# A change to a kernel

A Trainium2 kernel in raw Bass. Each change is traced through the code before it is run; then its result is given, and at the end why.

## The inputs

From the reference program:

~~~python
D_MODEL = 2048
BATCH = 1
SEQ = 256
DEPTH = 2
MEM_TOKENS = 256
EPS = 1e-6
ROPE_THETA = 10000.0
Q_BLOCK = 128
MLA_HEADS = D_MODEL // 256
QK_NOPE_DIM = 128
QK_ROPE_DIM = 64
QK_HEAD_DIM = QK_NOPE_DIM + QK_ROPE_DIM
V_HEAD_DIM = 128
Q_LORA_RANK = D_MODEL // 4
KV_LORA_RANK = D_MODEL // 8
MLA_WIDTH = MLA_HEADS * V_HEAD_DIM
CONV_WIDTH = D_MODEL // 4
CONV_K = 3
MEM_HEADS = 4
MEM_HEAD_DIM = D_MODEL // 16
MEM_WIDTH = MEM_HEADS * MEM_HEAD_DIM
MIX_WIDTH = MLA_WIDTH + CONV_WIDTH + MEM_WIDTH
IN_SPLITS = (Q_LORA_RANK, KV_LORA_RANK, QK_ROPE_DIM, CONV_WIDTH, CONV_WIDTH, CONV_WIDTH, MEM_WIDTH, MIX_WIDTH)
IN_COLS = Q_LORA_RANK + KV_LORA_RANK + QK_ROPE_DIM + 3 * CONV_WIDTH + MEM_WIDTH + MIX_WIDTH
DEPTH_2 = 1
GRID_W = 64
CTX_LEN = 256
N_MIXERS = 3
N_MOD = 6
MLP_HIDDEN = 4 * D_MODEL
NORM_EPS = 1e-6
FNET_GROUPS = 8
FNET_GROUP_DIM = D_MODEL // FNET_GROUPS
HGRN_EXPAND = 128
HGRN_HEADS = D_MODEL // HGRN_EXPAND
HGRN_DK = HGRN_EXPAND
HGRN_CHUNK = 16
def setup_inputs(seed=0):
    out = dict(first_inputs(seed))
    for name, value in second_inputs(seed + 1).items():
        if name != "x":
            out[name + "_2"] = value
    return out
def setup_inputs(seed=0):
    import zlib
    import numpy as np
    out = dict(_drawn_inputs(seed))
    spreads = {}
    factors = {'q_norm_g': 8.0, 'kv_norm_g': 8.0, 'mem_norm_g': 8.0, 'b_mod_2': 6.4, 'norm_g_2': 4.31}
    for name, (base, spread) in spreads.items():
        noise = np.random.default_rng([zlib.crc32(name.encode()), seed]).standard_normal(out[name].shape)
        drawn = base * np.exp(spread * noise) if base else spread * noise
        out[name] = __import__('jax').numpy.asarray(drawn.astype(out[name].dtype))
    for name, factor in factors.items():
        out[name] = (out[name] * factor).astype(out[name].dtype)
    return out
~~~

## The kernel

This version passes the check below. Parts that the changes do not touch are left out, as marked.

~~~python
from contextlib import ExitStack
import concourse.bass as bass
from concourse import mybir
F32 = mybir.dt.float32
F32R = mybir.dt.float32r
I32 = mybir.dt.int32
BF16 = mybir.dt.bfloat16
ALU = mybir.AluOpType
ACT = mybir.ActivationFunctionType
AX_X = mybir.AxisListType.X
P = 128
D = 2048
SEQ = 256
MT = SEQ // P
KT = D // P
DEPTH = 2
HEADS, NOPE, ROPE, VD = 8, 128, 64, 128
QHEAD = NOPE + ROPE
QL, KVL = 512, 256
QLT, KVT = QL // P, KVL // P
CW = 512
CT = CW // P
MH = 4
EPS = 1e-6
NMOD = 6
MODCOLS = NMOD * D
C_Q = 0
C_KV = C_Q + QL
C_GB = C_KV + KVL + ROPE
C_GC = C_GB + CW
C_XIN = C_GC + CW
C_QM = C_XIN + CW
C_GATE = C_QM + MH * P
UNITW = 2048
RAW = 4
HIR = 4
AHEAD = 3
GROUPS = (
# ... lines 39 to 44 left out
NG = len(GROUPS)
UNIT_AT = [sum(g[3] for g in GROUPS[:i]) for i in range(NG + 1)]
LU = UNIT_AT[-1]
LH = 2 * LU
H_AT = [2 * u for u in UNIT_AT]
G_OF = {name: i for i, name in reversed(list(enumerate(g[0] for g in GROUPS)))}
ENDED = {H_AT[g + 1]: g for g in range(NG)}
MK_END = H_AT[1] - 2
assert LU % RAW == 0 and LH % HIR == 0 and NG % 2 == 1
FN_H = DEPTH * LH
ML_H = FN_H + 32
END_H = ML_H + 4 * 64
def acc_of(g):
    return (g + 1) % 2
def group_of(s):
    return max(g for g in range(NG) if H_AT[g] <= s)
ACT_READS = [g for g in range(NG) if GROUPS[g][1] != "FP"]
DVE_READS = [g for g in range(NG) if GROUPS[g][0] in ("mem", "uq", "wo") or GROUPS[g][1] == "FP"]
PAIRED = [g for g in range(NG) if GROUPS[g][1] == "FP"]
def act_reads(l, g):
    return l * len(ACT_READS) + sum(r <= g for r in ACT_READS)
def dve_reads(l, g):
    return l * len(DVE_READS) + sum(r <= g for r in DVE_READS)
ACT0, DVE0 = act_reads(DEPTH - 1, NG - 1), dve_reads(DEPTH - 1, NG - 1)
DVE1 = DVE0 + 4
BY_TOKEN = (FN_H - 8, ML_H - 8, END_H - 8)
def free_after(step):
    late = any(s + 4 <= step < s + 8 for s in BY_TOKEN)
    return step - (2 if late else 1) * HIR + 1
def stage_end(step):
    return min(s + 8 for s in BY_TOKEN if step < s + 8)
GATE_PART = (2, 0, 1, 3)
QK_AT = [59 + 3 * h for h in range(HEADS)] + [84 + 3 * h for h in range(MH)]
NH = HEADS + MH
PT_LAG, PV_LAG = 4, 6
NORM_LAG, T_LAG, HI_LAG, KPE_LAG = 2, 4, 5, 6
C_CONV = 2 * KT + QLT + KVT
G_CONST = C_CONV + 3 * CT + 10
X_SQ_AT = (6, 2)
X_N_AT = (9, 5)
X_T_AT = (11, 9)
LAT_AT = (H_AT[G_OF["qlat"] + 1], H_AT[G_OF["kvlat"] + 1])
MSQ_AT = (0, 1, 2, 3)
MSUM_AT, MROW_AT = 5, 8
MEM_AT = {f: 4 * (f // 4 - 1) + f % 4 // 2 for f in range(4, KT)}
MEM_HEAD = {f: LH - 10 + 2 * f for f in range(4)}
MOD_PASS = ((0, 4, 0), (2 * D, 2, 64), (3 * D, 4, 96), (5 * D, 2, 160))
MOD_UNITS = 192
MRING = 3
MOD_LEAD = 4
M3_BUSY = {q + PV_LAG for q in QK_AT}
HEAVY = ({21, 24, 26, 28, 30, 31, 32, 33, 39, 40, 41, 42, 44, 46, 48, 49, 51, 52, 54, 55, 56, 63} | set(range(64, 69)) | {72, 77, 84, 91, 98, 119, 126, 133}
         | {e + i for e in (88, 96, 104, 112) for i in range(2)} | {120, 128, 136})
def mod_slots():
    for l in range(DEPTH):
        for s in range(LH):
            if (18 <= s < 139 and s not in HEAVY or l and s in (3, 6, 7)) and l * LH + s < BY_TOKEN[0] - 3:
                yield l * LH + s
    for s in range(1, 22):
        if s % 8:
            yield FN_H + s
    for q in range(2):
        for s in range(64):
            if s % 8 in (2, 3, 5, 6) and (q or s > 8):
                yield ML_H + 64 * q + s
def may_sum(step):
    if step < FN_H:
        s = step % LH
        return 18 <= s < LH - 1 and s not in M3_BUSY and s - 1 not in M3_BUSY and step < BY_TOKEN[0] - 1
    if step < ML_H:
        return step < BY_TOKEN[1] - 1
    return 37 <= (step - ML_H) % 64 <= 44
MOD_LAST = [p[2] for p in MOD_PASS[1:]] + [MOD_UNITS]
def pass_of(j):
    return max(c for c, p in enumerate(MOD_PASS) if p[2] <= j)
def mod_plan():
    units, sums, free = {}, {}, -1
    for step in mod_slots():
        if len(units) == MOD_UNITS or step <= free:
            continue
        units[step] = len(units)
        if len(units) in MOD_LAST:
            free = step + 2
            while not may_sum(free):
                free += 1
            sums[free] = MOD_LAST.index(len(units))
    return units, sums
MOD_AT, MOD_SUM = mod_plan()
assert len(MOD_AT) == MOD_UNITS and len(MOD_SUM) == len(MOD_PASS)
MOD_END = {c: step for step, c in MOD_SUM.items()}
CV_AT = 6
GATE_ROW = (114, 116, 118, 121)
assert MOD_END[1] < LH + GATE_ROW[0] and MOD_END[2] < BY_TOKEN[1]
PI = 3.1415925
INV_TURN = 0.15915494309189535
ROUNDER = 12582912.0
TURN_PARTS = (6.28125, 0.001934051513671875, 1.255422830581665e-06, 2.430840251310684e-10)
def half_of(step):
    if step >= FN_H:
        return 1024
    g = GROUPS[group_of(step % LH)]
    return g[2] * g[4] // 2
def build_program(nc, x, memt, positions, small, w_in, w_uq, w_ukv, w_mk, w_mv, w_o, post_g,
                  consts, rope_c, dft, cvec, bmod, ng2, w_mod, w_fnet, w_mlp_in, w_mlp_out, out):
    scratch = nc.dram_tensor("mod_rows", [2 * KT, P], F32).ap()
    ctx = ExitStack()
    with ctx:
        origin = nc.sbuf_base + (-nc.sbuf_base) % 64
        def at(name, shape, kb, dt=F32):
            return nc.alloc_sbuf_tensor_at(name, shape, dt, offset=origin + int(kb * 1024))
        def sem(name):
            return ctx.enter_context(nc.semaphore(name))
        H = at("H", [P, 2, KT, SEQ], 0, F32R)
        Y = at("Y", [P, 2, KT, SEQ], 32, F32R)
        Hhi, Hlo, Yhi, Ylo = H[:, 0], H[:, 1], Y[:, 0], Y[:, 1]
# ... lines 160 to 162 left out
        X = at("X", [P, MT, D], 112)
        A = 128
# ... lines 165 to 170 left out
        U = at("U", [P, CT, SEQ + 2], A + 6)
# ... lines 172 to 175 left out
        O = at("O", [P, KT, SEQ], A + 12)
# ... lines 177 to 188 left out
        V = at("V", [P, MT, HEADS * VD], A + 42)
# ... lines 190 to 203 left out
        AB = at("AB", [P, KT, SEQ], 32)
# ... lines 205 to 211 left out
        vtmp = at("vtmp", [P, 4, SEQ], A + 36)
# ... lines 213 to 223 left out
        modT = at("modT", [P, NMOD * KT], m + 0.8125)
        ngs = at("ngs", [P, 4 * KT], m + 1.1875)
        R = at("R", [P, 2 * KT], m + 1.4375)
        A1 = at("A1", [P, KT], m + 1.5625)
        S1 = at("S1", [P, KT], m + 1.625)
        A2 = at("A2", [P, KT], m + 1.6875)
# ... lines 230 to 232 left out
        SS, MS, RS = 0, 4, 8
        LS, LM, LR = 12, 16, 20
        NM, RSUM, RINV = 24, 28, 32
        OM, OR = 46, 48
        POW, EPSC, MX = 50, 52, 54
        PS, PN, XP, XN = 64, 5, 80, 3
        cvx = at("cvx", [P, 96], m + 2.34375)
        assert origin + (m + 2.71875) * 1024 <= nc.sbuf_top
        banks = ctx.enter_context(nc.psum_tensor("banks", [P, 8, 512], F32))
        flat_banks = banks.rearrange("p b n -> p (b n)")
        acc = [flat_banks[:, 1024 * i:1024 * (i + 1)] for i in range(2)]
        M = [banks[:, 4 + i, :] for i in range(4)]
        pair = [flat_banks[:, 1024 * i:1024 * (i + 1)] for i in range(4)]
        MODCOL = 480
        def bank(g):
            return banks[:, g, :]
# ... lines 249 to 251 left out
        acc_act, acc_dve = sem("acc_act"), sem("acc_dve")
# ... lines 253 to 262 left out
        LN = ("ss", "rstd", "norm", "T", "hi", "lo")
# ... lines 264 to 268 left out
        g_tanh, y_val, y_hi, y_lo = map(sem, ("g_tanh", "y_val", "y_hi", "y_lo"))
        row_sq, o_ms, o_rstd, x_new, x_ms = map(sem, ("row_sq", "o_ms", "o_rstd", "x_new", "x_ms"))
        mod_in = [sem(f"mod_in{i}") for i in range(MRING)]
        mod_used, mod_T, mod_out = map(sem, ("mod_used", "mod_T", "mod_out"))
        r_ready, r_T, rows_ready, rows_out = map(sem, ("r_ready", "r_T", "rows_ready", "rows_out"))
        row_in = [sem(f"row_in{i}") for i in range(2)]
        token_done, row_out, x_part = map(sem, ("token_done", "row_out", "x_part"))
        csx_ready, ab_ps, ab_out, ab_val, f_ps, f_pq, f_mix, f_hi, f_lo = map(sem, (
            "csx_ready", "ab_ps", "ab_out", "ab_val", "f_ps", "f_pq", "f_mix", "f_hi", "f_lo"))
        x2_xn, x2_T, x2_val, x2_hi, x2_lo = map(sem, ("x2_xn", "x2_T", "x2_val", "x2_hi", "x2_lo"))
        x_copied, x_sum, conv_in, conv_out = map(sem, ("x_copied", "x_sum", "conv_in", "conv_out"))
        sel_set, cv_T, cv_ready = sem("sel_set"), sem("cv_T"), sem("cv_ready")
        first_hi, first_lo, mem_first = sem("first_hi"), sem("first_lo"), sem("mem_first")
        m_cross, m_pre, m_sq, m_hi, m_lo = map(sem, ("m_cross", "m_pre", "m_sq", "m_hi", "m_lo"))
        fin_step, stored = sem("fin_step"), sem("stored")
        def flat(ap):
            return ap.rearrange("p h n -> p (h n)")
        def load_unit(sp, u, dst, src):
            if u >= RAW:
                sp.wait_ge(half_used, 2 * (u - RAW) + 2)
            sp.dma_start(dst, src).then_inc(raw_in[u % RAW], 16)
        def loaded(step):
            u = step // 2
            return (first_in, 16) if step == 0 else (raw_in[u % RAW], 16 * (u // RAW + 1))
        def weight_rows(w, k0, nk, c0, n):
            return w[k0 * P:(k0 + nk) * P, c0:c0 + n].rearrange("(k p) n -> p k n", p=P)
        def slot(u, nk, n):
            return raw[u % RAW][:, 0:nk * n].rearrange("p (k n) -> p k n", k=nk)
        def hi_part(step, n):
            for i, s in enumerate(BY_TOKEN):
                if s <= step < s + 4:
                    return early[i][:, step - s, 0:n]
            return whi[step % HIR][:, 0:n]
        def split_hi(act, step):
            u, n = step // 2, half_of(step)
            arrived, n_in = loaded(step)
            act.wait_ge(arrived, n_in)
            if step >= HIR:
                act.wait_ge(half_used, free_after(step))
            nc.scalar.activation(hi_part(step, n), raw[u % RAW][:, (step % 2) * n:(step % 2) * n + n],
                                 ACT.Copy).then_inc(hi_ready, 1)
        def split_lo(dve, step):
            u, n = step // 2, half_of(step)
            dve.wait_ge(hi_ready, step + 1)
            part = slice((step % 2) * n, (step % 2) * n + n)
            nc.vector.tensor_tensor(wlo[u % RAW][:, part], raw[u % RAW][:, part],
                                    hi_part(step, n).bitcast(F32), ALU.subtract).then_inc(lo_ready, 1)
        def mm(o, a, b, start, stop):
            return nc.tensor.matmul(o, a, b, start=start, stop=stop, skip_group_check=True)
        def halves(step, width, nk):
            n = nk * width
            hi = hi_part(step, n).rearrange("p (k n) -> p k n", n=width)
            lo = wlo[step // 2 % RAW][:, (step % 2) * n:(step % 2) * n + n].rearrange("p (k n) -> p k n", n=width)
            return hi, lo
        def fm_half(step, ps, act_in, cols, k0, nk, first, last, width, only=None):
            hi, lo = halves(step, width, nk)
            ah, al = act_in
            for kk in only or range(nk):
                k = k0 + kk
                for t, col in enumerate(cols):
                    o = ps[:, t * SEQ:(t + 1) * SEQ]
                    mm(o, col(hi[:, kk, :]), ah[:, k, :], first and kk == 0 and t % 2 == 0, False)
                    mm(o, col(hi[:, kk, :]), al[:, k, :], False, False)
                    w = mm(o, col(lo[:, kk, :]), ah[:, k, :], False, last and kk == nk - 1)
            return w
        def tm_half(step, ps, act_in, k0, nk, first, last, width, tokens=range(MT)):
            hi, lo = halves(step, width, nk)
            ah, al = act_in
            for kk in range(nk):
                k = k0 + kk
                for t in tokens:
                    o = ps[:, t * 512:t * 512 + width]
                    tok = slice(t * P, (t + 1) * P)
                    mm(o, ah[:, k, tok], hi[:, kk, :], first and kk == 0, False)
                    mm(o, ah[:, k, tok], lo[:, kk, :], False, False)
                    w = mm(o, al[:, k, tok], hi[:, kk, :], False, last and kk == nk - 1)
            return w
        def paired(l, g):
            return l * len(PAIRED) + PAIRED.index(g) + 1
        def fp_half(step, ps, k0, nk, first, last):
            hi, lo = halves(step, 256, nk)
            for kk in range(nk):
                k = k0 + kk
                for t in range(2):
                    cols = slice(t * P, (t + 1) * P)
                    mm(ps[:, 512 * t:512 * t + 512], hi[:, kk, cols], H[:, :, k, :], first and kk == 0, False)
                    w = mm(ps[:, 512 * t:512 * t + SEQ], lo[:, kk, cols], Hhi[:, k, :], False, last and kk == nk - 1)
            return w
        def pair_half(step, b0, k0, nk, first, last):
            hi, lo = halves(step, 512, nk)
            for kk in range(nk):
                k = k0 + kk
                for t in range(4):
                    cols = slice(t * P, (t + 1) * P)
                    mm(banks[:, b0 + t, :], hi[:, kk, cols], H[:, :, k, :], first and kk == 0, False)
                    w = mm(banks[:, b0 + t, 0:SEQ], lo[:, kk, cols], Hhi[:, k, :], False, last and kk == nk - 1)
            return w
        def ukv_half(step, ps, k, first, last):
            hi, lo = halves(step, 512, 1)
            fm_half(step, ps, (kvh, kvl), [lambda w: w[:, 0:NOPE], lambda w: w[:, 256:256 + NOPE]], k, 1, first, last, 512)
            def vcols(w):
                return w[:, 0, :].rearrange("p (h c) -> p h c", h=2)[:, :, NOPE:NOPE + VD]
            for t in range(MT):
                o = ps[:, 512 + t * SEQ:512 + (t + 1) * SEQ].rearrange("p (h c) -> p h c", h=2)
                tok = slice(t * P, (t + 1) * P)
                mm(o, kvh[:, k, tok], vcols(hi), first and t == 0, False)
                mm(o, kvh[:, k, tok], vcols(lo), False, False)
                w = mm(o, kvl[:, k, tok], vcols(hi), False, last)
            return w
        def latent_tile(w, k):
            return M[2 * w + k // 2][:, k % 2 * SEQ:(k % 2 + 1) * SEQ]
        def x2_place(f):
            return bank(4 + f // 2 % 4)[:, f % 2 * SEQ:(f % 2 + 1) * SEQ]
        four = [lambda w, t=t: w[:, t * P:(t + 1) * P] for t in range(4)]
        def mem_tile(l, f):
            return memx[:, f, :] if l == 0 else memr[:, f // 4 % 2, f % 4, :]
        def mod(i):
            return modT[:, i * KT:(i + 1) * KT]
        def ng(i):
            return ngs[:, i * KT:(i + 1) * KT]
        block = ctx.enter_context(nc.Block())
        @block.sync
        def _(sp):
            mem_w = (w_mk, w_mv)
            def load_mods(step):
                for s in (step, step + 1):
                    if s in MOD_AT:
                        j = MOD_AT[s]
                        if j >= MRING:
                            sp.wait_ge(mod_used, j - MRING + 1)
                        col, groups, j0 = MOD_PASS[pass_of(j)]
                        n, k = P // groups, (j - j0) * (P // groups)
                        sp.dma_start(modw[j % MRING][:, :], w_mod[k:k + n, col:col + 1024 * groups].rearrange(
                            "n (e c) -> n e c", e=groups)).then_inc(mod_in[j % MRING], 16)
            def load_mem(b):
                sp.dma_start(memr[:, b % 2, :, :], memt[4 * b:4 * b + 4].rearrange("k p n -> p k n")).then_inc(memr_in[b % 2], 16)
            def load_memx(b):
                sp.dma_start(memx[:, 4 * b:4 * b + 4, :], memt[4 * b:4 * b + 4].rearrange("k p n -> p k n")).then_inc(mem_in[b], 16)
# ... lines 407 to 410 left out
            for l in range(DEPTH):
# ... lines 412 to 414 left out
                for g, (name, kind, width, units, nk) in enumerate(GROUPS):
                    for i in range(units):
                        at_unit = UNIT_AT[g] + i
                        u = l * LU + at_unit
                        if kind == "MEM":
# ... lines 420 to 423 left out
                            if l == 0 and i == 3:
# ... lines 425 to 427 left out
                                sp.dma_start(pos[:, :], positions.partition_broadcast(P)).then_inc(rope_in, 16)
                                sp.dma_start(modT[:, :], bmod).then_inc(vec_in, 16)
                                sp.dma_start(ngs[:, :], ng2).then_inc(vec_in, 16)
                            if l == 0 and i == 4:
# ... lines 432 to 486 left out
            def power(m0, r0, done, n=1):
                nc.gpsimd.tensor_tensor(sc[:, r0:r0 + n], sc[:, m0:m0 + n], sc[:, POW:POW + n], ALU.pow).then_inc(done, 1)
            def rstd(s0, m0, r0, done):
                nc.gpsimd.tensor_tensor(sc[:, m0:m0 + 2], sc[:, s0:s0 + 2], sc[:, EPSC:EPSC + 2], ALU.add).then_inc(pool_step, 1)
                pool.wait_ge(pool_step, next(n_rstd))
                power(m0, r0, done, 2)
# ... lines 493 to 512 left out
        def _(act):
            def square(t, n):
                nc.scalar.activation(junk[:, :], X[:, t, :], ACT.Square, scale=D ** -0.5,
                                     accum_out=sc[:, SS + 2 + t:SS + 3 + t]).then_inc(sq_step, 1)
                act.wait_ge(sq_step, n)
            def row_square(tile, n, t):
                q = junk[:, t * 512 + 1024 * (n % 2):(t + 1) * 512 + 1024 * (n % 2)]
                nc.scalar.activation(q, tile, ACT.Square, scale=D ** -0.5,
                                     accum_out=sc[:, PS + PN * t + n:PS + PN * t + n + 1]).then_inc(row_sq, 1)
            def row_squares(tiles, n):
                for t in range(MT):
                    row_square(tiles[t], n, t)
            def x_squares(stage, t):
                for c in range(2):
                    act.wait_ge(x_new, 2 + 4 * stage + 2 * t + c + 1)
                    nc.scalar.activation(junk[:, 1024 * c:1024 * (c + 1)], X[:, t, 1024 * c:1024 * (c + 1)], ACT.Square, scale=D ** -0.5,
                                         accum_out=sc[:, XP + XN * t + c:XP + XN * t + c + 1]).then_inc(x_part, 1)
                act.wait_ge(x_part, 4 * stage + 2 * t + 2)
            def token_end(stage, t):
                if t == 0:
                    act.wait_ge(token_done, stage + 1)
                else:
                    act.wait_ge(half_used, BY_TOKEN[stage] + 8)
            def round_mem(l, f):
                if l == 0:
                    act.wait_ge(mem_first if f < 2 else mem_in[f // 4], 16)
                else:
                    act.wait_ge(memr_in[f // 4 % 2], 16 * (f // 8 + 1))
                if f >= 8:
                    act.wait_ge(half_used, l * LH + 4 * (f // 4 - 2) + 3 + f % 4 // 2)
                nc.scalar.activation(memh[:, f % 8, :], mem_tile(l, f), ACT.Copy,
                                     scale=gs[:, KT + f:KT + f + 1]).then_inc(mem_hi, 1)
# ... lines 545 to 558 left out
            def write_row(i):
                act.wait_ge(rows_ready, i + 1)
                act.dma_start(scratch[i * KT:(i + 1) * KT, :], rows[i][:, :]).then_inc(rows_out, 16)
            def spread_row(i):
                part = scratch[i * KT:(i + 1) * KT, :]
                act.wait_ge(rows_out, 16 * i + 16)
                act.dma_start(rowb[:, :], part.rearrange("k p -> (k p)").partition_broadcast(P)).then_inc(row_in[i], 16)
            def rotary_hi(l, i):
                act.wait_ge(rope_out, l * 5 + i + 1)
                if i == 0:
                    nc.scalar.activation(krh[:, :], kr[:, :], ACT.Copy).then_inc(rope_hi, 1)
                else:
                    nc.scalar.activation(qr[0:64, 2 * i - 2, :], qpe[0:64, i - 1, :], ACT.Copy)
                    nc.scalar.activation(qr[64:128, 2 * i - 1, :], qpe[64:128, i - 1, :], ACT.Copy).then_inc(rope_hi, 1)
# ... lines 573 to 625 left out
            def latent_hi(l, w, nt):
                hi = (qlh, kvh)[w]
                for k in range(nt):
                    if k % 2 == 0:
                        act.wait_ge(lat[w]["T"], l * nt // 2 + k // 2 + 1)
                    r = (QLT if w else 0) + k
                    nc.scalar.activation(hi[:, k, :], latent_tile(w, k), ACT.Copy, scale=gs[:, 2 * KT + r:2 * KT + r + 1]).then_inc(lat[w]["hi"], 1)
            for l in range(DEPTH):
                base = l * LH
                for s in range(LH):
# ... lines 636 to 689 left out
                    if X_T_AT[l] <= s < X_T_AT[l] + KT // 2:
                        for f in (2 * (s - X_T_AT[l]), 2 * (s - X_T_AT[l]) + 1):
                            act.wait_ge(x_T, l * KT + f + 1)
                            nc.scalar.activation(Hhi[:, f, :], M[f % 4][:, 0:SEQ], ACT.Copy,
                                                 scale=gs[:, f:f + 1]).then_inc(x_hi, 1)
                    for w, nt in ((0, QLT), (1, KVT)):
                        if s == LAT_AT[w] + NORM_LAG:
# ... lines 697 to 714 left out
                    for i in range(8):
                        g = G_OF["gate"] + i
                        if s == H_AT[g + 1] + 1:
                            act.wait_ge(acc_dve, dve_reads(l, g))
                            nc.scalar.activation(xhalf[acc_of(g)][:, :, :], gate[:, i % 2 * 2:i % 2 * 2 + 2, :], ACT.Tanh, scale=0.5).then_inc(g_tanh, 1)
                    for i in range(4):
                        if s == H_AT[G_OF["gate"] + 2 * i + 2] + 2:
# ... lines 722 to 745 left out
            for g in range(KT // 2 + 2):
# ... lines 747 to 751 left out
                if g >= 2:
                    act.wait_ge(f_mix, g - 1)
                    nc.scalar.activation(Hhi[:, 2 * g - 4:2 * g - 2, :], mix[:, g % 2, :, :], ACT.Copy).then_inc(f_hi, 1)
            for s in range(32):
                if FN_H + s + AHEAD < ML_H:
                    split_hi(act, FN_H + s + AHEAD)
                if s and s % 8 == 0:
                    n = s // 8 - 1
                    act.wait_ge(half_used, FN_H + s)
                    row_squares([acc[n % 2][:, t * 512:(t + 1) * 512] for t in range(MT)], n)
                    act.wait_ge(row_sq, 2 * (4 * DEPTH + n) + 2)
                    act.sem_inc(acc_act, 1)
            for t in range(MT):
                token_end(1, t)
                row_square(acc[1][:, t * 512:(t + 1) * 512], 3, t)
                if t:
                    split_hi(act, ML_H)
                    split_hi(act, ML_H + 1)
                x_squares(1, t)
            act.wait_ge(row_sq, 2 * 4 * (DEPTH + 1))
            act.sem_inc(acc_act, 1)
            def x2_value(p):
                act.wait_ge(x2_T, p + 1)
                if p >= 2:
                    act.wait_ge(x2_lo, p - 1)
                for f in (2 * p, 2 * p + 1):
                    nc.scalar.activation(vtmp[:, f % 4, :], x2_place(f), ACT.Identity, scale=A2[:, f:f + 1],
                                         bias=modT[:, 3 * KT + f:3 * KT + f + 1]).then_inc(x2_val, 1)
            def x2_round(p):
                act.wait_ge(x2_val, 2 * p + 2)
                nc.scalar.activation(Hhi[:, 2 * p:2 * p + 2, :], vtmp[:, 2 * p % 4:2 * p % 4 + 2, :], ACT.Copy).then_inc(x2_hi, 1)
            for p in range(AHEAD):
                x2_value(p)
                if p == 1:
                    split_hi(act, ML_H + 2)
                x2_round(p)
            def whole_squares(j):
                act.wait_ge(acc_dve, DVE1 + 12 + j + 1)
                row_squares([otok[:, t, j * 512:(j + 1) * 512] for t in range(MT)], j)
            for q in range(4):
                base = ML_H + 64 * q
                for s in range(64):
                    more = q == 0 and s + AHEAD < KT // 2
                    if more:
# ... lines 796 to 800 left out
                    if s in (8, 16, 24, 32):
                        j = s // 8 - 1
                        act.wait_ge(half_used, base + s)
                        nc.scalar.activation(cross[:, :, :], banks[:, 4 * (j % 2):4 * (j % 2) + 4, SEQ:], ACT.Copy).then_inc(m_cross, 1)
                        act.wait_ge(m_sq, 4 * q + j + 1)
                        nc.scalar.activation(Yhi[:, 4 * j:4 * j + 4, :], sqr[:, :, :], ACT.Copy).then_inc(m_hi, 1)
# ... lines 807 to 818 left out
        def _(dve):
            def tt(o, a, b, op):
                return nc.vector.tensor_tensor(o, a, b, op)
            def step(ins, n):
                ins.then_inc(rope_step, 1)
                dve.wait_ge(rope_step, n)
            n_rope = 5 + len(TURN_PARTS)
            def angles():
                dve.wait_ge(rope_in, 32)
                step(nc.vector.tensor_copy(ang[:, 1, :], pos[:, :]), 1)
                step(nc.vector.tensor_scalar(sinT[:, :], ang[:, 1, :], ropev[:, 0:1], None, ALU.mult), 2)
                step(nc.vector.tensor_scalar(cosT[:, :], sinT[:, :], INV_TURN, ROUNDER, ALU.mult, ALU.add), 3)
                step(nc.vector.tensor_scalar(cosT[:, :], cosT[:, :], ROUNDER, None, ALU.subtract), 4)
                for i, part in enumerate(TURN_PARTS):
                    step(nc.vector.scalar_tensor_tensor(sinT[:, :], cosT[:, :], -part, sinT[:, :], ALU.mult, ALU.add), 5 + i)
                step(nc.vector.tensor_scalar(ang[:, 0, :], sinT[:, :], -PI, PI, ALU.max, ALU.min), n_rope)
                nc.vector.tensor_scalar(ang[:, 1, :], ang[:, 0, :], 0.5, None, ALU.mult).then_inc(ang_ready, 1)
            def mem_rest(l, f):
                dve.wait_ge(mem_hi, l * KT + f + 1)
                nc.vector.scalar_tensor_tensor(meml[:, f % 8, :], mem_tile(l, f), gs[:, KT + f:KT + f + 1],
                                               memh[:, f % 8, :].bitcast(F32), ALU.mult, ALU.subtract).then_inc(mem_lo, 1)
            def residual(n):
                for t in range(MT):
                    nc.vector.scalar_tensor_tensor(X[:, t, :], otok[:, t, :], sc[:, OR + t:OR + t + 1], X[:, t, :],
                                                   ALU.mult, ALU.add).then_inc(x_new, 1)
                dve.wait_ge(x_new, 2 * n + 2)
            def token_residual(stage, t, a, gain):
                dve.wait_ge(row_sq, 2 * (4 * (DEPTH + stage) - 1) + t + 1)
                nc.vector.tensor_reduce(sc[:, OM + t:OM + t + 1], sc[:, PS + PN * t:PS + PN * t + PN], AX_X, ALU.add).then_inc(o_ms, 1)
                tt(otok[:, t, 1536:], a[:, t * 512:(t + 1) * 512], gain[:, 1536:], ALU.mult).then_inc(row_out, 1)
                dve.wait_ge(row_out, 2 * stage + t + 1)
                dve.wait_ge(o_rstd, DEPTH - 1 + 2 * stage + t + 1)
                for c in (slice(0, D // 2), slice(D // 2, D)):
                    nc.vector.scalar_tensor_tensor(X[:, t, c], otok[:, t, c], sc[:, OR + t:OR + t + 1], X[:, t, c],
                                                   ALU.mult, ALU.add).then_inc(x_new, 1)
            def token_norm(stage, t):
                dve.wait_ge(x_part, 4 * stage + 2 * t + 2)
                nc.vector.tensor_reduce(sc[:, MS + 2 + t:MS + 3 + t], sc[:, XP + XN * t:XP + XN * t + XN], AX_X, ALU.add).then_inc(x_ms, 1)
                dve.wait_ge(x_rstd, DEPTH + 2 * stage + t + 1)
            def scaled_rows(a, gain, n, squared):
                for t in range(MT):
                    dve.wait_ge(row_sq, squared + t + 1)
                    w = tt(otok[:, t, n * 512:(n + 1) * 512], a[:, t * 512:(t + 1) * 512], gain[:, n * 512:(n + 1) * 512], ALU.mult)
                return w
            def row_sums():
                return nc.vector.tensor_reduce(sc[:, OM:OM + 2], sc[:, PS:PS + MT * PN].rearrange("p (t n) -> p t n", t=MT), AX_X, ALU.add)
            def mod_unit(at_step):
# ... lines 866 to 873 left out
                if j == j0:
                    if c:
                        dve.wait_ge(mod_T, c)
                    nc.vector.tensor_scalar(modacc[:, :], modw[j % MRING][:, :], co, None, ALU.mult).then_inc(mod_used, 1)
                else:
                    dve.wait_ge(mod_used, j)
                    nc.vector.scalar_tensor_tensor(modacc[:, :], modw[j % MRING][:, :], co, modacc[:, :],
                                                   ALU.mult, ALU.add).then_inc(mod_used, 1)
            def mod_added(at_step):
                if at_step - 1 in MOD_SUM:
                    c = MOD_SUM[at_step - 1]
                    col, groups, _ = MOD_PASS[c]
                    dve.wait_ge(mod_T, c + 1)
                    cols = modT[:, col // P:col // P + 8 * groups].rearrange("p (e t) -> p e t", e=groups)
                    tt(cols, M[3][:, MODCOL:MODCOL + 8 * groups].rearrange("p (t e) -> p e t", e=groups), cols, ALU.add).then_inc(mod_out, 1)
            def mod_step(at_step):
                if at_step in MOD_AT:
                    mod_unit(at_step)
# ... lines 892 to 901 left out
            def wo_ended(l, i):
                dve.wait_ge(post_in, 16 * l + 16)
                scaled_rows(acc[acc_of(G_OF["wo"] + i)], post, i, 2 * (4 * l + i)).then_inc(acc_dve, 1)
# ... lines 905 to 925 left out
            def halves_of(g):
                return acc[acc_of(g)].rearrange("p (t e n) -> p t e n", t=2, e=2)[:, :, 0, :]
            def rotary_lo(l, i):
                dve.wait_ge(rope_hi, l * 5 + i + 1)
                if i == 0:
                    w = tt(krl[:, :], kr[:, :], krh[:, :].bitcast(F32), ALU.subtract)
                else:
                    tt(qr[64:128, 2 * i - 2, :], qpe[0:64, i - 1, :], qr[0:64, 2 * i - 2, :].bitcast(F32), ALU.subtract)
                    w = tt(qr[0:64, 2 * i - 1, :], qpe[64:128, i - 1, :], qr[64:128, 2 * i - 1, :].bitcast(F32), ALU.subtract)
                w.then_inc(rope_lo, 1)
# ... lines 936 to 980 left out
            def latent_rest(l, w, nt):
                lo, hi = ((qll, qlh), (kvl, kvh))[w]
                for k in range(nt):
                    if k % 2 == 0:
                        dve.wait_ge(lat[w]["hi"], l * nt + k + 2)
                    r = (QLT if w else 0) + k
                    i = nc.vector.scalar_tensor_tensor(lo[:, k, :], latent_tile(w, k), gs[:, 2 * KT + r:2 * KT + r + 1],
                                                       hi[:, k, :].bitcast(F32), ALU.mult, ALU.subtract)
                i.then_inc(lat[w]["lo"], 1)
            def rotary_keys(l):
                dve.wait_ge(swap_in, 5 * l + 1)
                tt(kr[:, :], M[0][:, 0:SEQ], cosT[:, :], ALU.mult)
                tt(swap[:, :], swap[:, :], sinT[:, :], ALU.mult).then_inc(rope_prod, 1)
                dve.wait_ge(rope_prod, 5 * l + 1)
                tt(kr[:, :], kr[:, :], swap[:, :], ALU.add).then_inc(rope_out, 1)
                dve.wait_ge(rope_out, 5 * l + 1)
            for l in range(DEPTH):
                base = l * LH
                for s in range(LH):
# ... lines 1000 to 1060 left out
                    if l == 0 and s == MSUM_AT:
                        dve.wait_ge(mem_sum, 1)
                        nc.vector.tensor_scalar(sc[:, SS:SS + 2], M[0][:, 0:2], 1.0 / D, None, ALU.mult).then_inc(mem_ss, 1)
                    if l == 0 and s == MROW_AT - 1:
                        dve.wait_ge(mem_rstd, 1)
# ... lines 1066 to 1074 left out
                    for t in range(MT):
                        if s == X_N_AT[l] + t:
                            dve.wait_ge(x_rstd, l + 1)
                            nc.vector.tensor_scalar(xn[:, t, :], X[:, t, :], sc[:, RS + 2 + t:RS + 3 + t], None, ALU.mult).then_inc(x_xn, 1)
                    if X_T_AT[l] <= s < X_T_AT[l] + KT // 2:
                        for f in (2 * (s - X_T_AT[l]), 2 * (s - X_T_AT[l]) + 1):
                            dve.wait_ge(x_hi, l * KT + f + 1)
                            nc.vector.scalar_tensor_tensor(Hlo[:, f, :], M[f % 4][:, 0:SEQ], gs[:, f:f + 1],
                                                           Hhi[:, f, :].bitcast(F32), ALU.mult, ALU.subtract).then_inc(x_lo, 1)
                    mod_step(base + s)
                    for w, nt in ((0, QLT), (1, KVT)):
# ... lines 1086 to 1113 left out
            for t in range(MT):
                token_residual(0, t, acc[acc_of(NG - 1)], post)
                token_norm(0, t)
                nc.vector.tensor_scalar(csx[:, t, :], cs[:, t, :], sc[:, RS + 2 + t:RS + 3 + t], None, ALU.mult).then_inc(csx_ready, 1)
            dve.wait_ge(row_out, 2)
            dve.sem_inc(acc_dve, 1)
# ... lines 1120 to 1124 left out
            for g in range(KT // 2 + 2):
                if g >= 2:
                    dve.wait_ge(f_hi, g - 1)
                    tt(Hlo[:, 2 * g - 4:2 * g - 2, :], mix[:, g % 2, :, :], Hhi[:, 2 * g - 4:2 * g - 2, :].bitcast(F32),
                       ALU.subtract).then_inc(f_lo, 1)
                if g < KT // 2:
                    if g >= 2:
# ... lines 1132 to 1140 left out
                if FN_H + s + AHEAD < ML_H:
                    split_lo(dve, FN_H + s + AHEAD)
                mod_step(FN_H + s)
                if s and s % 8 == 0:
                    i = s // 8 - 1
                    if i == 0:
                        dve.wait_ge(row_in[0], 16)
                    scaled_rows(acc[i % 2], rowb, i, 2 * (4 * DEPTH + i)).then_inc(acc_dve, 1)
            dve.wait_ge(mod_out, 3)
            nc.vector.scalar_tensor_tensor(A2[:, :], mod(4), 1.0, ng(2), ALU.add, ALU.mult)
            dve.wait_ge(acc_dve, DVE0 + 3)
            for t in range(MT):
                token_residual(1, t, acc[1], rowb)
                if t:
                    split_lo(dve, ML_H)
                token_norm(1, t)
                for c in (slice(0, D // 2), slice(D // 2, D)):
                    nc.vector.tensor_scalar(xn[:, t, c], X[:, t, c], sc[:, RS + 2 + t:RS + 3 + t], None, ALU.mult).then_inc(x2_xn, 1)
            dve.wait_ge(row_out, 4)
            dve.sem_inc(acc_dve, 1)
            def x2_rest(p):
                dve.wait_ge(x2_hi, p + 1)
                tt(Hlo[:, 2 * p:2 * p + 2, :], vtmp[:, 2 * p % 4:2 * p % 4 + 2, :], Hhi[:, 2 * p:2 * p + 2, :].bitcast(F32),
                   ALU.subtract).then_inc(x2_lo, 1)
            for p in range(AHEAD):
                x2_rest(p)
                if p < 2:
                    split_lo(dve, ML_H + 1 + p)
            def final_gain(j):
                if j == 0:
                    dve.wait_ge(row_in[1], 16)
                dve.wait_ge(acc_dve, DVE1 + 12 + j + 1)
                for t in range(MT):
                    c = slice(j * 512, (j + 1) * 512)
                    w = tt(fin[:, t, c], otok[:, t, c], rowb[:, c], ALU.mult)
                w.then_inc(fin_step, 1)
            for q in range(4):
                base = ML_H + 64 * q
                for s in range(65 if q < 3 else 64):
                    if s < 64:
# ... lines 1181 to 1192 left out
                    if s in (8, 16, 24, 32):
                        j = s // 8 - 1
                        n = 4 * q + j + 1
                        dve.wait_ge(m_cross, n)
                        tt(pre[:, :, :], banks[:, 4 * (j % 2):4 * (j % 2) + 4, 0:SEQ], cross[:, :, :], ALU.add).then_inc(m_pre, 1)
                        dve.wait_ge(m_pre, n)
                        nc.vector.scalar_tensor_tensor(flat(sqr[:, :, :]), flat(pre[:, :, :]), 0.0, flat(pre[:, :, :]),
                                                       ALU.max, ALU.mult).then_inc(m_sq, 1)
                        dve.wait_ge(m_hi, n)
                        tt(Ylo[:, 4 * j:4 * j + 4, :], sqr[:, :, :], Yhi[:, 4 * j:4 * j + 4, :].bitcast(F32),
                           ALU.subtract).then_inc(m_lo, 1)
                    if s in (40, 48, 56, 64):
                        j = s // 8 - 5
# ... lines 1206 to 1232 left out
        def _(pe):
            pe.wait_ge(ones_set, 1)
            def sums_read(at_step):
                n = sum(t < at_step for t in MOD_SUM)
                if n:
                    pe.wait_ge(mod_out, n)
            def mod_sums(at_step):
                c = MOD_SUM[at_step]
                groups = MOD_PASS[c][1]
                pe.wait_ge(mod_used, MOD_LAST[c])
                pe.wait_ge(sel_set, 1)
                own = sel[:, 0:4] if groups == 4 else sel[:, 4:6]
                for t in range(8):
                    i = mm(M[3][:, MODCOL + groups * t:MODCOL + groups * (t + 1)], modacc[:, t * P:(t + 1) * P], own, True, True)
                i.then_inc(mod_T, 1)
            for l in range(DEPTH):
                base = l * LH
                for s in range(LH if l + 1 < DEPTH else LH - 8):
# ... lines 1251 to 1358 left out
                    if name == "mem":
# ... lines 1360 to 1364 left out
                        if step == 0:
# ... lines 1366 to 1371 left out
                            continue
                        pe.wait_ge(mem_lo, l * KT + k0 + n)
                        pe.wait_ge(lo_ready, step + 1)
                        if v:
# ... lines 1376 to 1382 left out
                    if first and g > 1:
                        of = max(g - 2, 0)
                        if of in ACT_READS:
                            pe.wait_ge(acc_act, act_reads(l, of))
                        if of and of in DVE_READS:
                            pe.wait_ge(acc_dve, dve_reads(l, of))
                    if name == "qlat":
                        pe.wait_ge(x_lo, l * KT + k0 + n)
                    if name == "uq" and first:
                        pe.wait_ge(lat[0]["lo"], l + 1)
                    if name == "ukv" and first:
                        pe.wait_ge(lat[1]["lo"], l + 1)
                    if name == "wo":
                        pe.wait_ge(y_lo, l * 4 + GATE_PART.index(k0 // 4) + 1)
                    pe.wait_ge(lo_ready, step + 1)
                    a = acc[acc_of(g)]
# ... lines 1399 to 1407 left out
            def by_token(stage, ps, act_in):
                for t in range(MT):
                    for i in range(8):
                        step = BY_TOKEN[stage] + i
                        if t == 0:
                            if stage == 0:
                                pe.wait_ge(y_lo, (DEPTH - 1) * 4 + GATE_PART.index(i // 2) + 1)
                            pe.wait_ge(lo_ready, step + 1)
                        w = tm_half(step, ps, act_in, 2 * i, 2, i == 0, i == 7, 512, [t])
                        if t:
                            w.then_inc(half_used, 1)
                        elif i == 7:
                            w.then_inc(token_done, 1)
            pe.wait_ge(acc_act, act_reads(DEPTH - 1, NG - 3))
            pe.wait_ge(acc_dve, dve_reads(DEPTH - 1, NG - 3))
            by_token(0, acc[acc_of(NG - 1)], (Yhi, Ylo))
# ... lines 1424 to 1448 left out
            for s in range(24):
# ... lines 1450 to 1454 left out
                if s % 8 == 0:
                    if n < 2:
                        pe.wait_ge(f_pq, 2 * n + 2)
                    else:
                        pe.wait_ge(acc_act, ACT0 + n - 1)
                        pe.wait_ge(acc_dve, DVE0 + n - 1)
                pe.wait_ge(f_lo, min(s + 1, KT // 2))
                pe.wait_ge(lo_ready, step + 1)
                tm_half(step, acc[n % 2], (Hhi, Hlo), 2 * (s % 8), 2, s % 8 == 0, s % 8 == 7, 512).then_inc(half_used, 1)
            def x2_tile(f, t):
                return nc.tensor.transpose(x2_place(f)[:, t * P:(t + 1) * P], xn[:, t, f * P:(f + 1) * P], ident[:, :])
            pe.wait_ge(acc_act, ACT0 + 2)
            pe.wait_ge(acc_dve, DVE0 + 2)
            by_token(1, acc[1], (Hhi, Hlo))
            pe.wait_ge(mod_out, 3)
            pe.wait_ge(acc_dve, DVE0 + 3)
            for t in range(MT):
                pe.wait_ge(x2_xn, 2 * t + 1)
                for f in range(8):
                    w = x2_tile(f, t)
                    if t and f % 2:
                        w.then_inc(x2_T, 1)
            for q in range(4):
                for s in range(64 if q < 3 else 56):
                    n = s // 8
                    step = ML_H + 64 * q + s
                    if step in MOD_SUM:
                        pe.wait_ge(m_pre, 4 * q + 4)
                        mod_sums(step)
                    if q == 2 and s == 38:
                        pe.wait_ge(m_pre, 4 * q + 4)
                        pe.wait_ge(r_ready, 2)
                        nc.tensor.transpose(M[3][0:KT, 0:P], R[:, KT:], ident[:, :]).then_inc(r_T, 1)
                    if s % 8 == 0:
                        if n < 2:
                            if q:
                                pe.wait_ge(acc_dve, DVE1 + 4 * (q - 1) + 2 * n + 2)
                            elif n:
                                pe.wait_ge(x2_val, KT)
                        elif n < 4:
                            pe.wait_ge(m_pre, 4 * q + n - 1)
                        else:
                            pe.wait_ge(m_pre, 4 * q + (3 if n < 6 else 4))
                    if q < 2 and n == 7 and s % 8 == 0:
                        sums_read(step)
                    if q == 2 and n == 7 and s % 8 == 0:
                        pe.wait_ge(rows_ready, 2)
                    if q == 0 and n < 1:
                        pe.wait_ge(x2_lo, s + 1)
                    if n == 4:
                        pe.wait_ge(m_lo, 4 * q + (s - 32) // 2 + 1)
                    pe.wait_ge(lo_ready, step + 1)
                    k0 = 2 * (s % 8)
                    if n < 4:
                        w = pair_half(step, 4 * (n % 2), k0, 2, k0 == 0, k0 == 14)
                    else:
                        w = tm_half(step, pair[n - 4], (Yhi, Ylo), k0, 2, k0 == 0, k0 == 14, 512)
                    w.then_inc(half_used, 1)
                    if q == 0 and s < 4:
                        pe.wait_ge(x2_xn, 2 * MT)
                        pe.wait_ge(x2_val, 2 * s + 2)
                        for f in (8 + 2 * s, 9 + 2 * s):
                            for t in range(MT):
                                w = x2_tile(f, t)
                        w.then_inc(x2_T, 1)
            pe.wait_ge(m_pre, 16)
            by_token(2, pair[3], (Yhi, Ylo))
def kernel(**inputs):
    import numpy as np
    import concourse.bacc as bacc
    from concourse.bass_utils import run_bass_kernel_spmd
    a = {k: np.asarray(v) for k, v in inputs.items()}
    def fm(v):
        return np.ascontiguousarray(np.moveaxis(v.reshape(*v.shape[:-1], -1, P), -1, -2))
# ... lines 1529 to 1534 left out
    sign = np.tile(np.repeat(np.array([-1.0, 1.0], np.float32), half), 2)
    rope_c = np.stack([np.tile(freq, P // half), sign], axis=1).astype(np.float32)
# ... lines 1537 to 1552 left out
    aps = {k: nc.dram_tensor(f"in_{k}", v.shape, mybir.dt.from_np(v.dtype), kind="ExternalInput").ap() for k, v in arrays.items()}
    out = nc.dram_tensor("out_0", [SEQ, D], F32, kind="ExternalOutput").ap()
# ... lines 1555 to 1558 left out
~~~

## The check

Each version is built for the chip and then run in the instruction-level simulator with its race detector on. The run must end, and the outputs must be finite and agree with the reference within bounds. A version can fail by a data race, a semaphore race, a deadlock, NaN or inf, wrong values, a read of memory that it has not written, or a refusal by the build. The simulator fills memory that was never written with NaN and refuses most reads of bytes that still belong to an earlier tile. The race detector takes semaphore waits and drains, with what follows from them, as order. Queue order serves between TensorE's matmuls and transposes, except in the row-tile case below; on another engine it does not order a compute instruction's write after an earlier compute instruction's read, whatever the distance. It also counts as data races, when nothing orders them, two engines on one PSUM bank and 32-partition quadrant, reads included; two matmuls from different row tiles of one tiling mode into one bank and quadrant; and two Pool instructions in which different Q7 cores both read or both write the same 16 partitions, the cores being counted from each operand's start partition. A wait on an engine's compute instruction covers its earlier compute instructions. Most reads of SBUF or PSUM bytes last written under another tensor's name are refused, padding included.

## Change 1, to the kernel above

~~~diff
--- before.py
+++ after.py
@@ -135,6 +135,8 @@
 CV_AT = 6
 GATE_ROW = (114, 116, 118, 121)
 assert MOD_END[1] < LH + GATE_ROW[0] and MOD_END[2] < BY_TOKEN[1]
+IDLE = 24
+XN_PART = (slice(0, 512), slice(512, 1024), slice(1024, D))
 PI = 3.1415925
 INV_TURN = 0.15915494309189535
 ROUNDER = 12582912.0
@@ -278,6 +280,7 @@
         x2_xn, x2_T, x2_val, x2_hi, x2_lo = map(sem, ("x2_xn", "x2_T", "x2_val", "x2_hi", "x2_lo"))
         x_copied, x_sum, conv_in, conv_out = map(sem, ("x_copied", "x_sum", "conv_in", "conv_out"))
         sel_set, cv_T, cv_ready = sem("sel_set"), sem("cv_T"), sem("cv_ready")
+        x2_T0, x2_T1, x2_hi0, x2_lo0 = map(sem, ("x2_T0", "x2_T1", "x2_hi0", "x2_lo0"))
         first_hi, first_lo, mem_first = sem("first_hi"), sem("first_lo"), sem("mem_first")
         m_cross, m_pre, m_sq, m_hi, m_lo = map(sem, ("m_cross", "m_pre", "m_sq", "m_hi", "m_lo"))
         fin_step, stored = sem("fin_step"), sem("stored")
@@ -354,9 +357,9 @@
                     mm(ps[:, 512 * t:512 * t + 512], hi[:, kk, cols], H[:, :, k, :], first and kk == 0, False)
                     w = mm(ps[:, 512 * t:512 * t + SEQ], lo[:, kk, cols], Hhi[:, k, :], False, last and kk == nk - 1)
             return w
-        def pair_half(step, b0, k0, nk, first, last):
+        def pair_half(step, b0, k0, nk, first, last, only=None):
             hi, lo = halves(step, 512, nk)
-            for kk in range(nk):
+            for kk in only or range(nk):
                 k = k0 + kk
                 for t in range(4):
                     cols = slice(t * P, (t + 1) * P)
@@ -764,14 +767,14 @@
             for t in range(MT):
                 token_end(1, t)
                 row_square(acc[1][:, t * 512:(t + 1) * 512], 3, t)
-                if t:
+                x_squares(1, t)
+                if t == 0:
                     split_hi(act, ML_H)
                     split_hi(act, ML_H + 1)
-                x_squares(1, t)
             act.wait_ge(row_sq, 2 * 4 * (DEPTH + 1))
             act.sem_inc(acc_act, 1)
             def x2_value(p):
-                act.wait_ge(x2_T, p + 1)
+                act.wait_ge(x2_T, p)
                 if p >= 2:
                     act.wait_ge(x2_lo, p - 1)
                 for f in (2 * p, 2 * p + 1):
@@ -780,7 +783,13 @@
             def x2_round(p):
                 act.wait_ge(x2_val, 2 * p + 2)
                 nc.scalar.activation(Hhi[:, 2 * p:2 * p + 2, :], vtmp[:, 2 * p % 4:2 * p % 4 + 2, :], ACT.Copy).then_inc(x2_hi, 1)
-            for p in range(AHEAD):
+            for f, turned, rounded in ((0, x2_T0, x2_hi0), (1, x2_T1, x2_hi)):
+                act.wait_ge(turned, 1)
+                nc.scalar.activation(vtmp[:, f, :], x2_place(f), ACT.Identity, scale=A2[:, f:f + 1],
+                                     bias=modT[:, 3 * KT + f:3 * KT + f + 1]).then_inc(x2_val, 1)
+                act.wait_ge(x2_val, f + 1)
+                nc.scalar.activation(Hhi[:, f, :], vtmp[:, f, :], ACT.Copy).then_inc(rounded, 1)
+            for p in range(1, AHEAD):
                 x2_value(p)
                 if p == 1:
                     split_hi(act, ML_H + 2)
@@ -1150,11 +1159,13 @@
             nc.vector.scalar_tensor_tensor(A2[:, :], mod(4), 1.0, ng(2), ALU.add, ALU.mult)
             dve.wait_ge(acc_dve, DVE0 + 3)
             for t in range(MT):
+                if t:
+                    split_lo(dve, ML_H)
                 token_residual(1, t, acc[1], rowb)
                 if t:
-                    split_lo(dve, ML_H)
+                    split_lo(dve, ML_H + 1)
                 token_norm(1, t)
-                for c in (slice(0, D // 2), slice(D // 2, D)):
+                for c in XN_PART if t else (slice(0, D // 2), slice(D // 2, D)):
                     nc.vector.tensor_scalar(xn[:, t, c], X[:, t, c], sc[:, RS + 2 + t:RS + 3 + t], None, ALU.mult).then_inc(x2_xn, 1)
             dve.wait_ge(row_out, 4)
             dve.sem_inc(acc_dve, 1)
@@ -1162,10 +1173,13 @@
                 dve.wait_ge(x2_hi, p + 1)
                 tt(Hlo[:, 2 * p:2 * p + 2, :], vtmp[:, 2 * p % 4:2 * p % 4 + 2, :], Hhi[:, 2 * p:2 * p + 2, :].bitcast(F32),
                    ALU.subtract).then_inc(x2_lo, 1)
-            for p in range(AHEAD):
+            for f, rounded, left in ((0, x2_hi0, x2_lo0), (1, x2_hi, x2_lo)):
+                dve.wait_ge(rounded, 1)
+                tt(Hlo[:, f, :], vtmp[:, f, :], Hhi[:, f, :].bitcast(F32), ALU.subtract).then_inc(left, 1)
+            for p in range(1, AHEAD):
                 x2_rest(p)
-                if p < 2:
-                    split_lo(dve, ML_H + 1 + p)
+                if p == 1:
+                    split_lo(dve, ML_H + 2)
             def final_gain(j):
                 if j == 0:
                     dve.wait_ge(row_in[1], 16)
@@ -1468,12 +1482,22 @@
             by_token(1, acc[1], (Hhi, Hlo))
             pe.wait_ge(mod_out, 3)
             pe.wait_ge(acc_dve, DVE0 + 3)
-            for t in range(MT):
-                pe.wait_ge(x2_xn, 2 * t + 1)
-                for f in range(8):
-                    w = x2_tile(f, t)
-                    if t and f % 2:
-                        w.then_inc(x2_T, 1)
+            pe.wait_ge(x2_xn, 1)
+            for f in range(8):
+                x2_tile(f, 0)
+            pe.wait_ge(acc_act, ACT0 + 3)
+            for i in range(IDLE):
+                mm(banks[:, i % 2, :], Hhi[:, 0, 0:P], Hhi[:, 0:2, :], True, True)
+            pe.wait_ge(x2_xn, 3)
+            x2_tile(0, 1).then_inc(x2_T0, 1)
+            for f in range(2, 8):
+                if f == 4:
+                    pe.wait_ge(x2_xn, 4)
+                w = x2_tile(f, 1)
+                if f % 2:
+                    w.then_inc(x2_T, 1)
+            pe.wait_ge(x2_val, 1)
+            x2_tile(1, 1).then_inc(x2_T1, 1)
             for q in range(4):
                 for s in range(64 if q < 3 else 56):
                     n = s // 8
@@ -1499,19 +1523,25 @@
                         sums_read(step)
                     if q == 2 and n == 7 and s % 8 == 0:
                         pe.wait_ge(rows_ready, 2)
-                    if q == 0 and n < 1:
+                    if q == 0 and 1 <= s < 8:
                         pe.wait_ge(x2_lo, s + 1)
                     if n == 4:
                         pe.wait_ge(m_lo, 4 * q + (s - 32) // 2 + 1)
                     pe.wait_ge(lo_ready, step + 1)
                     k0 = 2 * (s % 8)
                     if n < 4:
-                        w = pair_half(step, 4 * (n % 2), k0, 2, k0 == 0, k0 == 14)
+                        if step == ML_H:
+                            pe.wait_ge(x2_lo0, 1)
+                            pair_half(step, 0, 0, 2, True, False, [0])
+                            pe.wait_ge(x2_lo, 1)
+                            w = pair_half(step, 0, 0, 2, False, False, [1])
+                        else:
+                            w = pair_half(step, 4 * (n % 2), k0, 2, k0 == 0, k0 == 14)
                     else:
                         w = tm_half(step, pair[n - 4], (Yhi, Ylo), k0, 2, k0 == 0, k0 == 14, 512)
                     w.then_inc(half_used, 1)
                     if q == 0 and s < 4:
-                        pe.wait_ge(x2_xn, 2 * MT)
+                        pe.wait_ge(x2_xn, 2 + len(XN_PART))
                         pe.wait_ge(x2_val, 2 * s + 2)
                         for f in (8 + 2 * s, 9 + 2 * s):
                             for t in range(MT):
~~~

### Trace

1. Hunks in order.
 - Constants `IDLE = 24` and `XN_PART` (three column slices).
 - Four new semaphores: x2_T0, x2_T1, x2_hi0, x2_lo0.
 - `pair_half` gains `only`.
 - ACT stage 1: the splits of ML_H and ML_H+1 move from t=1 to the end of t=0 (raw, whi, hi_ready).
 - ACT: `x2_value` waits `x2_T >= p`; tiles 0 and 1 are handled singly (vtmp, Hhi, bank 4).
 - DVE: `split_lo` of ML_H and ML_H+1 move (wlo, lo_ready); xn for t=1 comes in three pieces; Hlo tiles 0 and 1 are done singly.
 - PE: transposes are reordered (banks 4-7), with 24 filler matmuls into banks 0 and 1.
 - PE main loop: step ML_H is split in two, and the x2_lo and x2_xn waits change.

2. Earlier ACT splits: could whi or raw still be in use? `free_after(ML_H)`: BY_TOKEN[1] = ML_H-8, and its late range is ML_H-4..ML_H-1, so ML_H is not late and the wait is half_used >= ML_H-3. by_token(1) increments half_used only on t=1, from ML_H-8; the fifth increment is step ML_H-4, the former tenant of that whi slot. ML_H+1 waits for ML_H-2 in the same way. The raw load of that unit waits half_used 2*(u-4)+2 = ML_H-6. Each slot is free.

3. Can that wait, now ahead of ACT's t=1 work, lock? The t=1 matmuls of by_token(1) have no wait; only t=0 waits lo_ready, for steps to ML_H-1, which the FN loops supply with s+3 up to 31. Before the splits, `x_squares(1, 0)` waits x_new 7 and 8 from DVE's t=0 residual, which needs row_sq of t=0, already issued. DVE's `split_lo(dve, ML_H)` waits hi_ready ML_H+1, which comes before anything ACT awaits from DVE for t=1. No cycle appears.

4. wlo for ML_H reuses the slot of steps ML_H-8 and ML_H-7. DVE's hi_ready wait carries ACT's half_used wait of at least ML_H-3, so those readers are done. Hi splits stay in order ML_H, +1, +2, as do lo splits, so both counts keep their meaning. All three primed steps exist before the main loop.

5. junk on ACT: `row_square` for t=1, n=3 writes columns 1536-2047, and `x_squares(1,1)` c=1 writes 1024-2047, now without splits between. Is the rewrite ordered? x_squares waits x_new 9 and 10, which DVE raises after waiting row_sq of that t=1 row. The semaphore chain orders it.

6. xn pieces: t=0 raises x2_xn to 2; t=1 raises it to 3 (columns to 512), 4 (to 1024), 5 (to 2048). PE waits 1 for t=0 tiles 0-7 (columns 0-1023). It waits 3 for t=1 tiles 0, 2, 3, and `if f == 4` waits 4 for tiles 4-7. Tile 1 lies in the first 512 columns. Tiles 8 and up wait `2 + len(XN_PART)` = 5. Every transpose reads finished columns.

7. Filler: `mm(banks[:, i % 2, :], Hhi[:, 0, 0:P], Hhi[:, 0:2, :], True, True)`. Output is 512 fp32, one bank; the moving operand is [P,2,256], as with `H[:, :, k, :]` in fp_half. Hhi was written by ACT, and f_lo waits precede on PE. Banks 0 and 1 held FNet group n=2. Its readers: ACT's third increment is ACT0+3, DVE's third is DVE0+3, and PE waits both. ACT and DVE stage 1 reads are in banks 2 and 3, so no bank is shared. ACT0+3 is raised at s=24, before ACT's stage 1 work, so the wait ends.

8. Does the filler's read of Hhi race with ACT's rewrite? ACT writes Hhi tile 0 after x2_T0, which a later PE transpose raises; a wait on that covers earlier matmuls, by_token(1) included. Tile 1 follows x2_T1. Hlo writes follow x2_hi0 and x2_hi, hence the same points. Ordered.

9. Bank 4 holds tiles 0 and 1. Could PE write tile 1 while ACT reads tile 0? After `x2_tile(0, 1)`, PE goes to banks 5, 6, 7, then `pe.wait_ge(x2_val, 1)`: ACT's read of tile 0 is complete. ACT reads tile 1 only after x2_T1. PE returns to bank 4 for tiles 8 and 9 after x2_val 2. ACT's p=1 read of bank 5 waits x2_T 1, raised by tile 3, the last write there. Banks are separated throughout.

10. Counts. x2_T: tiles 3, 5, 7 give 1, 2, 3; s=0 gives 4, s=3 gives 7. x2_value(p) needs p: p=3 meets tile 7, p=4 meets tiles 8 and 9, p=7 meets 7. x2_val: 1, 2, then pairs to 16, matching `x2_val, KT`. x2_hi: tile 1 gives 1, p=1 gives 2, so x2_rest's p+1 holds; x2_lo likewise reaches p+1. Any use of x2_T or x2_xn in omitted lines is not visible.

11. vtmp reuse: p=2 writes slots 0 and 1 after x2_lo >= 1, raised by DVE's tile 1 subtraction. Tile 0's subtraction is earlier on DVE and so covered; ACT's own reads in the rounding precede x2_hi, for which DVE waited. p=1 uses slots 2 and 3. The first vtmp write still follows x2_xn 3, now through x2_T0, as it did through the old x2_T. A2 and modT are ordered through the same point and mod_out 3.

12. Step ML_H: first call only=[0], k=0, start True on each of banks 0-3 over 512 columns, after `x2_lo0, 1`. Second call only=[1], k=1, first False, so it accumulates, after `x2_lo, 1`. `[0]` is truthy as a list, so `only or range(nk)` works. The second call's w carries half_used, one increment as before. Step 1 reads tiles 2 and 3 after x2_lo 2. Banks 2 and 3 were last read by DVE before x2_xn 3 and by ACT before the row_sq DVE awaited. The sums are the old sums.

13. Deadlock among the new waits: PE tile 0 → ACT x2_val 1 → PE tile 1 → ACT tile 1 → DVE x2_lo 1. ACT's x2_value(2) then needs x2_lo 1, which DVE raises before x2_rest(1). DVE's `split_lo(dve, ML_H + 2)` follows ACT's split at p=1, ahead of `x2_round(1)`. The chain runs forward.

14. Weighing: no fault found. The riskiest new access is the tile 1 transpose into bank 4 beside ACT's read of tile 0, closed by `pe.wait_ge(x2_val, 1)`; next is the filler in banks 0 and 1, closed by the acc_act and acc_dve waits. What remains is the chance of an omitted line tied to the old x2_T or x2_xn counts. The forecast is a pass.

Verdict before the run: it passes the check (chance of passing: 88 in 100).

### Result

The version passed the check. It also gave the right result on a Trainium2 chip.

## Why change 1 passed

A near version failed with a data race:

~~~text
PsumBankConflict: PSUM bank conflict (core 0): Activation READ(banks) and the earlier PE WRITE(banks) both use PSUM bank 4, partitions 0-31, and nothing orders them: the earlier instruction is PE instruction #5185 and engine Activation is only synchronized with PE instructions through #5184.
Prior Instruction I-12718 :  PE Matmult out=[dt.float32@banks_set+2432:[[4096, 128], [1, 128]]] in=[dt.float32@ident_123_set:[[128, 128], [1, 128]], dt.float32@xn_77_set+2176:[[4096, 128], [1, 128]]] start_tensor_calc=True stop_tensor_calc=True is_transpose=True tile_size=(128, 128) tile_position=(0, 0)  update:S[x2_T]++1
[cut]
~~~

From that version to this one:

~~~diff
--- before.py
+++ after.py
@@ -281,5 +281,5 @@
         x_copied, x_sum, conv_in, conv_out = map(sem, ("x_copied", "x_sum", "conv_in", "conv_out"))
         sel_set, cv_T, cv_ready = sem("sel_set"), sem("cv_T"), sem("cv_ready")
-        x2_T0, x2_hi0, x2_lo0 = sem("x2_T0"), sem("x2_hi0"), sem("x2_lo0")
+        x2_T0, x2_T1, x2_hi0, x2_lo0 = map(sem, ("x2_T0", "x2_T1", "x2_hi0", "x2_lo0"))
         first_hi, first_lo, mem_first = sem("first_hi"), sem("first_lo"), sem("mem_first")
         m_cross, m_pre, m_sq, m_hi, m_lo = map(sem, ("m_cross", "m_pre", "m_sq", "m_hi", "m_lo"))
@@ -775,5 +775,5 @@
             act.sem_inc(acc_act, 1)
             def x2_value(p):
-                act.wait_ge(x2_T, p + 1)
+                act.wait_ge(x2_T, p)
                 if p >= 2:
                     act.wait_ge(x2_lo, p - 1)
@@ -784,5 +784,5 @@
                 act.wait_ge(x2_val, 2 * p + 2)
                 nc.scalar.activation(Hhi[:, 2 * p:2 * p + 2, :], vtmp[:, 2 * p % 4:2 * p % 4 + 2, :], ACT.Copy).then_inc(x2_hi, 1)
-            for f, turned, rounded in ((0, x2_T0, x2_hi0), (1, x2_T, x2_hi)):
+            for f, turned, rounded in ((0, x2_T0, x2_hi0), (1, x2_T1, x2_hi)):
                 act.wait_ge(turned, 1)
                 nc.scalar.activation(vtmp[:, f, :], x2_place(f), ACT.Identity, scale=A2[:, f:f + 1],
@@ -1489,12 +1489,14 @@
             for i in range(IDLE):
                 mm(banks[:, i % 2, :], Hhi[:, 0, 0:P], Hhi[:, 0:2, :], True, True)
-            for f in range(8):
-                if f % 4 == 0:
-                    pe.wait_ge(x2_xn, 3 + f // 4)
+            pe.wait_ge(x2_xn, 3)
+            x2_tile(0, 1).then_inc(x2_T0, 1)
+            for f in range(2, 8):
+                if f == 4:
+                    pe.wait_ge(x2_xn, 4)
                 w = x2_tile(f, 1)
-                if f == 0:
-                    w.then_inc(x2_T0, 1)
-                elif f % 2:
+                if f % 2:
                     w.then_inc(x2_T, 1)
+            pe.wait_ge(x2_val, 1)
+            x2_tile(1, 1).then_inc(x2_T1, 1)
             for q in range(4):
                 for s in range(64 if q < 3 else 56):
~~~

The delicate place is PSUM bank 4. `x2_place` puts tiles 0 and 1 both there, and ACT now reads tile 0 alone while PE still has tile 1's second token half to transpose. The printed check counts two engines on one bank and quadrant as a race when nothing orders them, even at disjoint columns; the Trainium skill's PSUM page says that on the chip two engines there at the same time collide, at disjoint columns too.

The near version shows it. Its PE write at `banks_set+2432` is bank 4, column 384 (2432 = 4·512 + 384), from `xn` offset 2176 = 2048 + 128: tile 1, t = 1. It is #5185, while ACT was synchronized only through #5184. That is likely the tile 0 transpose carrying `x2_T0`, as the loop there issued tile 1 next. The message names only `READ(banks)`, so the tile 0 activation is the likely reader.

This version issues tile 0, then tiles 2 to 7 in banks 5 to 7, and only after `pe.wait_ge(x2_val, 1)`, raised by ACT's read of tile 0, issues `x2_tile(1, 1).then_inc(x2_T1, 1)`. ACT reads tile 1 after `x2_T1`.

Tile 1 no longer raises `x2_T`, so tiles 3, 5 and 7 give 1, 2 and 3, which is what `act.wait_ge(x2_T, p)` needs.

The trace in hindsight. The forecast was right. Step 9 decided it: it asked about tile 1 written beside the read of tile 0 in bank 4 and closed it with `pe.wait_ge(x2_val, 1)`, the line the near version lacked. Step 10's recount also holds: `x2_T` reaches 3 by tile 7, 4 at s = 0 and 7 at s = 3. Step 10 left open other uses of `x2_T` and `x2_xn` in omitted lines, and step 14 carried that doubt; the simulator pass settles that none trips the check. The separate chip run gave the right result.

To carry over. When a consumer is let in after the first of two tiles sharing a PSUM bank, check that the second tile's PE write waits for that read to finish, and recount the semaphore the second tile used to raise.
